# A change to a kernel

A Trainium2 kernel in raw Bass. Each change is traced through the code before it is run; then its result is given, and at the end why.

## The inputs

From the reference program:

~~~python
D_MODEL = 1024
BATCH = 1
SEQ = 512
DEPTH = 2
GRID_W = 64
CTX_LEN = 256
HEAD_DIM = 64
N_Q_HEADS = 8
N_KV_HEADS = 2
GQA_GROUP = N_Q_HEADS // N_KV_HEADS
ATTN_WIDTH = N_Q_HEADS * HEAD_DIM
KV_WIDTH = N_KV_HEADS * HEAD_DIM
CONV_GROUPS = 4
CONV_WIDTH = CONV_GROUPS * 64
CONV_K = 3
FOURIER_GROUPS = 4
FOURIER_GROUP_DIM = 64
FOURIER_WIDTH = FOURIER_GROUPS * FOURIER_GROUP_DIM
N_BRANCHES = 3
D_FF = 4 * D_MODEL
Q_BLOCK = 128
ROPE_THETA = 10000.0
ROPE_HALF = HEAD_DIM // 2
EPS = 1e-6
N_MOD = 6
OFF_B = 0
OFF_C = OFF_B + CONV_WIDTH
OFF_X = OFF_C + CONV_WIDTH
OFF_F = OFF_X + CONV_WIDTH
OFF_Q = OFF_F + FOURIER_WIDTH
OFF_K = OFF_Q + ATTN_WIDTH
OFF_V = OFF_K + KV_WIDTH
OFF_G = OFF_V + KV_WIDTH
IN_WIDTH = OFF_G + N_BRANCHES * D_MODEL
N_EVEN = (DEPTH + 1) // 2
N_ODD = DEPTH // 2
CONF_WIDTH = D_MODEL // 2
CONF_KERNEL = 31
LRU_WIDTH = D_MODEL // 2
LRU_HEADS = 8
LRU_HEAD_DIM = LRU_WIDTH // LRU_HEADS
LRU_CONV = 4
LRU_C = 8.0
AB_OUT = CONF_WIDTH + LRU_WIDTH
def setup_inputs(seed=0):
    out = dict(first_inputs(seed))
    for name, value in second_inputs(seed + 1).items():
        if name != "x":
            out[name + "_2"] = value
    return out
def setup_inputs(seed=0):
    import zlib
    import numpy as np
    out = dict(_drawn_inputs(seed))
    spreads = {}
    factors = {'ctx': 2.874,
     'g_q': 8.0,
     'g_k': 8.0,
     'conf_ln_b_2': 3.896,
     'lru_b_a_2': 22.341,
     'lru_b_x_2': 8.0}
    for name, (base, spread) in spreads.items():
        noise = np.random.default_rng([zlib.crc32(name.encode()), seed]).standard_normal(out[name].shape)
        drawn = base * np.exp(spread * noise) if base else spread * noise
        out[name] = __import__('jax').numpy.asarray(drawn.astype(out[name].dtype))
    for name, factor in factors.items():
        out[name] = (out[name] * factor).astype(out[name].dtype)
    return out
~~~

## The kernel

This version passes the check below. Parts that the changes do not touch are left out, as marked.

~~~python
from contextlib import ExitStack
import numpy as np
import concourse.bass as bass
from concourse import mybir
F32 = mybir.dt.float32
F32R = mybir.dt.float32r
ALU = mybir.AluOpType
ACT = mybir.ActivationFunctionType
AX_X = mybir.AxisListType.X
P = 128
D = 1024
KB = D // P
SEQ = 512
CTX = 256
# ... lines 15 to 22 left out
TILE = KB * P
LEAD = 3
# ... lines 25 to 31 left out
MOD_AT = tuple(u for u in range(60) for _ in range(2 if u % 16 == 4 else 1))
MOD_BUFFERS = 3
# ... lines 34 to 116 left out
def stream_tiles(w):
    out = []
    def cols(m, first, n):
        part = m[:, first:first + n * P].reshape(KB, P, n, P)
# ... lines 121 to 129 left out
    def mix(length):
# ... lines 131 to 137 left out
        for i in range(0, rows.shape[1], TILE):
            t = np.zeros((P, TILE), np.float32)
            part = rows[:, i:i + TILE]
            t[:, :part.shape[1]] = part
            out.append(t)
    def fill(layer, stream):
        w_in, of = w["w_in"][layer], HALF_GROUPS[layer, stream][0]
        for kind, i in fill_tiles(layer, stream):
            if kind == "gate":
                cols(w_in, 14 * P + i % 2 * D + M_ORDER[i // 2] * P, 1)
            elif kind == "mod":
                part = w["w_mod"][of][i % 2 * 512:(i % 2 + 1) * 512, i // 2 * 256:(i // 2 + 1) * 256]
                out.append(part.reshape(4, P, 256).transpose(1, 0, 2).reshape(P, TILE))
# ... lines 151 to 154 left out
    def lru_gates():
        t = np.zeros((P, 2, 4, P), np.float32)
        for i, name in enumerate(("lru_w_a_2", "lru_w_x_2")):
# ... lines 158 to 161 left out
    def ffn(gate, up, down):
        for first, n in FFN_GROUPS:
# ... lines 164 to 166 left out
            for m in range(KB):
                t = np.zeros((P, TILE), np.float32)
                part = down[first * P:(first + n) * P, m * P:(m + 1) * P]
                t[:, :n * P] = part.reshape(n, P, P).transpose(1, 0, 2).reshape(P, n * P)
                out.append(t)
    for kind, layer, stream, at in plan()[0]:
# ... lines 173 to 177 left out
        elif kind == "front":
            for block in FRONT:
                if block == "dft":
                    dft()
                elif block == "mix":
                    mix(SEQ if stream == "main" else CTX)
# ... lines 184 to 270 left out
def shape_tables():
# ... lines 272 to 274 left out
    for g in range(2):
        s = slice(g * HEAD, (g + 1) * HEAD)
# ... lines 277 to 285 left out
class Counts:
    def __init__(self):
        self.n, self.i, self.per, self.at = {}, None, {}, {}
    def now(self, sem, more=0):
        n = self.n.get(id(sem), 0) + more
        if self.i is not None and id(sem) in self.per:
            return self.i * self.per[id(sem)] + n
        assert self.i is None or n - more == self.at.get(id(sem), 0), "a count that changes in a loop"
# ... lines 294 to 306 left out
def build(nc, ws, vecs, mats, ropes, x_in, ctx_in, bv_in, out, upto=None):
    steps, n_tiles = plan()
    if upto is not None:
        n_tiles = steps[upto][3]
        steps = steps[:upto]
    with ExitStack() as stack:
        def sb(name, shape, dt=F32):
            return stack.enter_context(nc.sbuf_tensor(name, shape, dt))
        def sem(name):
            return stack.enter_context(nc.semaphore(name))
        raw = sb("raw", [P, R, TILE])
        w_hi = sb("w_hi", [P, R, TILE], F32R)
        w_lo = sb("w_lo", [P, R, TILE], F32R)
        x = sb("x", [P, KB, SEQ])
        xc = sb("xc", [P, KB, CTX])
        h_hi = sb("h_hi", [P, KB, SEQ], F32R)
        h_lo = sb("h_lo", [P, KB, SEQ], F32R)
        y_hi = sb("y_hi", [P, KB, SEQ], F32R)
        y_lo = sb("y_lo", [P, KB, SEQ], F32R)
        z = sb("z", [P, 16, SEQ])
        kv = sb("kv", [P, 12, SEQ], F32R)
        scr = sb("scr", [P, 4, SEQ])
        vec = sb("vec", [P, N_VCOL])
        mat = sb("mat", [P, 4 * P])
        mod = sb("mod", [P, DEPTH, N_MOD * KB, 2])
        gain = sb("gain", [P, DEPTH, 2, 2, KB])
        c_act = sb("c_act", [P, 16])
        c_parts = sb("c_parts", [P, KB, 4], F32R)
        pair = sb("pair", [4, 2])
        mx = sb("mx", [P, 2, 4], F32R)
        small = sb("small", [P, 64])
        eps = sb("eps", [P, 1])
        decay = sb("decay", [P, 4])
        unused_root = sb("unused_root", [P, 1])
        unused_exp = sb("unused_exp", [P, 1])
        ones_r = sb("ones_r", [P, P], F32R)
        ident_r = sb("ident_r", [P, P], F32R)
        head_pick = sb("head_pick", [P, P])
        v_bias = sb("v_bias", [P, 8])
        o_bias = sb("o_bias", [P, 8])
        half_b = sb("half_b", [P, 8])
        half_ba = sb("half_ba", [P, 4])
        half_bx = sb("half_bx", [P, 4])
        half_decay = sb("half_decay", [P, 4])
        bank = [stack.enter_context(nc.psum_tensor(f"bank{i}", [P, SEQ], F32)) for i in range(4, 8)]
        ring = stack.enter_context(nc.psum_tensor("ring", [P, R, SEQ], F32))
        ones, ident, head_ones, causal = (mat[:, i * P:(i + 1) * P] for i in range(4))
        kvf = kv[:, :, :].rearrange("p a b -> p (a b)")
        nk = SEQ + CTX
        k_pair = kvf[:, 0:2 * nk].rearrange("p (g k) -> p g k", g=2)
        k_one = kvf[:, 2 * nk:4 * nk].rearrange("p (g k) -> p g k", g=2)
        v_hi = kvf[:, 4 * nk:6 * nk].rearrange("p (k g d) -> p k g d", k=KT_ALL, g=2)
# ... lines 359 to 362 left out
        gate_rows = slice(32, 40)
        row = (xv[gate_rows, 2, :], xv[gate_rows, 3, :])
        one_row = slice(0, 1)
# ... lines 366 to 388 left out
        t_ready = sem("t_ready")
        hi_ready = sem("hi_ready")
# ... lines 391 to 474 left out
        s_rstd = sem("rstd_ready")
# ... lines 476 to 491 left out
        def length(stream):
            return SEQ if stream == "main" else CTX
# ... lines 494 to 503 left out
        x_total = z[:, 0:2, CTX:]
        def x_square(k):
            return x_total if k == 0 else z[:, 2 + 2 * (k % 2):4 + 2 * (k % 2), CTX:]
        def summed(kind, layer, stream):
            return kind in ("roots", "norm2", "post_mix", "post_ffn") or (kind, layer) == ("pre_mix", 0)
        def first_roots(stream):
            return small[:, 56:60] if stream == "main" else small[:, 60:64]
        first_main = first_roots("main")
        CTX_BLOCKS = {**{56 + k: (k,) for k in range(6)}, 62: (6, 7)}
        CTX_LOWS = {**{57 + k: (k,) for k in range(5)}, 62: (5, 6), 63: (7,)}
        def ctx_normed(k):
            return z[:, k // 2 % 2, k % 2 * CTX:(k % 2 + 1) * CTX]
        def ctx_shift(k):
            return mod[:, 1, k:k + 1, 1:2].rearrange("p a b -> p (a b)")
        CTX_K, ctx_k_square = Z_B, z[:, Z_B + 1, :CTX]
        def summed_at(kind, layer, stream):
            return 0 if (kind, layer, stream) == ("roots", 0, "ctx") else 2
        root_cols, rstd_cols = small[:, 48:52], small[:, 52:56]
# ... lines 522 to 530 left out
        class Fill:
            def __init__(self, layer, stream, first, shares):
# ... lines 533 to 540 left out
                for t, (kind, i) in enumerate(self.tiles):
# ... lines 542 to 547 left out
                    if due is not None and (kind == "gate" or t == len(self.tiles) - 1):
# ... lines 549 to 604 left out
        def square_at(k, first, last=None):
# ... lines 606 to 618 left out
        def grouped(eng, n, first, body, C, per=None, size=R):
# ... lines 620 to 640 left out
        def _(sp):
# ... lines 642 to 668 left out
            for t in range(mid, end):
                load(t, ws[t], t - R + 1)
                for tile in range(N_MOD * KB):
                    before = MOD_AT[mod_last(*divmod(tile - MOD_BUFFERS, KB))] if tile >= MOD_BUFFERS else -LEAD - R
                    if t == max(mid, ff_main + before + LEAD + R):
                        mod_load(tile)
            last = n_tiles // R * R
# ... lines 676 to 683 left out
        def _(act):
# ... lines 685 to 852 left out
            def residual_parts(i, first, gain):
                begun(first)
                for k in range(KB):
                    act.wait_ge(s_x, C.next(s_x))
                    nc.scalar.activation(h_hi[:, k, :], x[:, k, :], ACT.Copy, scale=v(gain, k)).then_inc(hi_ready, 1)
# ... lines 858 to 903 left out
            def row_sent(h):
                if h == 7:
                    act.wait_ge(s_gated, 1)
                act.dma_start(row_of(h), row[0][h:h + 1, :].unsqueeze(1).to_broadcast([1, P, SEQ])).then_inc(s_row_at[h % 2], 16)
# ... lines 908 to 967 left out
            def step(ins):
                ins.then_inc(act_own, 1)
                act.wait_ge(act_own, C.next(act_own))
# ... lines 971 to 1064 left out
            def first_mod(first):
# ... lines 1066 to 1069 left out
                for k in range(KB):
                    nc.scalar.activation(xc_squares[:, k * CTX:(k + 1) * CTX], xc[:, k, :], ACT.Square).then_inc(s_xc_sq, 1)
# ... lines 1072 to 1164 left out
            def attention(layer, stream, first):
# ... lines 1166 to 1189 left out
                def unnormed(h):
                    b, s = h // 2, slice(h % 2 * HEAD, (h % 2 + 1) * HEAD)
# ... lines 1192 to 1264 left out
            def merge(layer, stream, first):
# ... lines 1266 to 1279 left out
                for j in range(4):
                    split(first + KB + j)
                    for m in (2 * j, 2 * j + 1):
                        act.wait_ge(t_ready, C.next(t_ready))
                        nc.scalar.activation(h_hi[:, m, :T], z[:, m, :T], ACT.Copy, scale=0.5).then_inc(hi_ready, 1)
            def ff(layer, stream, first):
# ... lines 1286 to 1296 left out
                for u in range(64):
                    body(first + u, u, 0)
                    for k in CTX_BLOCKS.get(u, ()):
                        if k == 0:
                            done(first + 55)
                        upper(1, lambda _: ctx_normed(k), lambda _: h_hi[:, k, :CTX], lambda _: ctx_shift(k))
            def kv_norm1(first):
# ... lines 1304 to 1308 left out
                nc.scalar.activation(ctx_k_square, ring[:, first % R, :CTX], ACT.Square).then_inc(sq_ready, 1)
                nc.scalar.activation(z[:, CTX_K, :CTX], ring[:, first % R, :CTX], ACT.Copy, scale=v("gk1")).then_inc(evac, 1)
                norm(1, "main", first, 0)
                done(first + 1)
                nc.scalar.activation(z[:, 13, :CTX], ring[:, (first + 1) % R, :CTX], ACT.Copy).then_inc(evac, 1)
                split(first + 1)
            def kv_tail():
                head_roots(0, CTX, C.now(ss_ready))
# ... lines 1317 to 1323 left out
            step(nc.scalar.activation(small[:, 0:4], lam, ACT.Abs))
            nc.scalar.activation(small[:, 4:8], small[:, 0:4], ACT.Exp, scale=-1.0).then_inc(s_lam, 1)
            for n, (kind, layer, stream, first) in enumerate(steps):
# ... lines 1327 to 1363 left out
                    ff(layer, stream, first)
        @block.tensor
        def _(pe):
            C = Counts()
            def three(o, a_hi, a_lo, b_hi, b_lo, start, stop):
                nc.tensor.matmul(o, a_hi, b_hi, start=start, stop=False)
                nc.tensor.matmul(o, a_hi, b_lo, start=False, stop=False)
                return nc.tensor.matmul(o, a_lo, b_hi, start=False, stop=stop)
            def ready(c, off=0):
                pe.wait_ge(w_ready, off + (c + 1))
                pe.wait_ge(post, off + (c + 1))
            def w(c, k, n=P):
                return w_hi[:, c % R, k * n:(k + 1) * n], w_lo[:, c % R, k * n:(k + 1) * n]
            def product(c, T, a_hi, a_lo, blocks=range(KB), o=None, last=True, first_k=0, before=None):
                o = ring[:, c % R, :T] if o is None else o
                for n, k in enumerate(blocks):
                    if before:
                        before(k)
                    m = three(o, *w(c, k), a_hi[:, k, :T], a_lo[:, k, :T], n == 0, n == len(blocks) - 1)
                if last:
                    m.then_inc(tile_done, 1)
            def abreast(c, n, T, k0, off=0):
                for u in range(n):
                    ready(c + u, off)
                for k in range(KB):
                    if k0 is not None:
                        pe.wait_ge(lo_ready, k0 + k + 1)
                    for u in range(n):
                        m = three(ring[:, (c + u) % R, :T], *w(c + u, k), h_hi[:, k, :T], h_lo[:, k, :T], k == 0, k == KB - 1)
                        if k == KB - 1:
                            m.then_inc(tile_done, 1)
            def sums(n, T, lhs, ps):
# ... lines 1396 to 1412 left out
            def x_spread():
                pe.wait_ge(s_x_rstd, 1)
                for tt in range(SEQ // P):
                    m = nc.tensor.matmul(bank[3][:, tt * P:(tt + 1) * P], first_main[:, tt:tt + 1].to_broadcast([P, P]),
                                         ident, start=True, stop=True)
# ... lines 1418 to 1429 left out
            def spread_rstd(T, spread):
                pe.wait_ge(s_rstd, C.next(s_rstd))
                for tt in range(T // P):
                    m = nc.tensor.matmul(spread[:, tt * P:(tt + 1) * P], rstd_cols[:, tt:tt + 1].to_broadcast([P, P]),
                                         ident, start=True, stop=True)
# ... lines 1435 to 1437 left out
            def first_mod():
                def columns(i):
                    pe.wait_ge(s_first_rows, 2 * (2 - i))
                    for j in range(KB):
                        m = nc.tensor.matmul(first_columns(i)[:, j, :], first_rows(i)[:, j // 4, j % 4 * P:(j % 4 + 1) * P],
                                             ident[0:2, 0:2], start=True, stop=True)
                    m.then_inc(s_first_cols, 1)
                pe.wait_ge(s_silu, 1)
                for t in range(FIRST):
# ... lines 1447 to 1452 left out
                    if t == KB + 2:
# ... lines 1454 to 1456 left out
                        column_sums(CTX, True, 0)
                        C.next(root_ready, CTX // P)
                        nc.tensor.matmul(bias_columns, bias_rows, ident[0:8, 0:8], start=True, stop=True)
                    if t == KB + 3:
                        columns(1)
                    if t == KB + 4:
                        spread_rstd(CTX, bank[0])
# ... lines 1464 to 1471 left out
            def v_turned(stream, at_post):
                T = length(stream)
                pe.wait_ge(post, at_post)
                for tt in range(T // P):
                    s = slice(tt * P, (tt + 1) * P)
                    m = nc.tensor.matmul(bank[3][:, s], z[:, 13, s], ident, start=True, stop=True)
# ... lines 1478 to 1486 left out
            def head_spread(n, T, qn0):
                pe.wait_ge(s_head_rows, C.next(s_head_rows))
                if n >= 2:
                    pe.wait_ge(s_qn, qn0 + n - 1)
                for tt in range(T // P):
                    t = slice(tt * P, (tt + 1) * P)
                    m = nc.tensor.matmul(bank[1 + n % 2][:, t], scr[:, 0, t], ident, start=True, stop=True)
                m.then_inc(s_rspread, 1)
            def kv_norm1(first):
                k0 = C.now(lo_ready)
                C.next(lo_ready, KB)
                ready(first)
                product(first, CTX, h_hi, h_lo, before=blocks_ready(k0))
                column_sums(SEQ, True, 2)
                C.next(root_ready, SEQ // P)
                ready(first + 1)
                product(first + 1, CTX, h_hi, h_lo)
                spread_rstd(SEQ, bank[0])
            def kv_tail(first):
                pe.wait_ge(sq_ready, C.next(sq_ready))
                for tt in range(CTX // P):
                    m = nc.tensor.matmul(bank[0][:, 2 * tt:2 * tt + 2], ctx_k_square[:, tt * P:(tt + 1) * P],
                                         head_ones[:, 0:P:HEAD], start=True, stop=True)
                m.then_inc(ss_ready, 1)
                C.next(root_ready)
                v_turned("ctx", first + R)
                C.next(lo_ready)
            def front(layer, stream, first):
                T, nf = length(stream), mix_tiles(stream)
                k0, qn0 = C.now(lo_ready), C.now(s_qn) + (1 if layer else 0)
                C.next(lo_ready, KB)
                def z_tile(c, before=None):
                    ready(c)
                    product(c, T, h_hi, h_lo, before=before)
# ... lines 1521 to 1524 left out
                if layer:
                    head_spread(0, CTX, 0)
# ... lines 1527 to 1531 left out
                for tt in range(T // P):
                    s = slice(tt * P, (tt + 1) * P)
                    for fb in range(2):
                        m = three(bank[tt][:, fb * 256:(fb + 1) * 256], y_hi[:, 2 + fb, s], y_lo[:, 2 + fb, s],
# ... lines 1536 to 1541 left out
                for parity in range(2):
# ... lines 1543 to 1546 left out
                    for fb in range(2):
                        for idx in range(2 * nkt):
                            cs, kt = divmod(idx, nkt)
                            a = slice(fb * 256 + cs * P, fb * 256 + (cs + 1) * P)
                            b = 4 + parity * nkt + kt
                            m = three(bank[fb][:, parity * half:(parity + 1) * half], y_hi[:, b, a], y_lo[:, b, a],
# ... lines 1553 to 1578 left out
                product(c + 8, T, h_hi, h_lo, o=bank[2][:, :T])
            def attention(layer, stream, first):
# ... lines 1581 to 1597 left out
                def fill(i):
                    for t, k in fl.share(i):
# ... lines 1600 to 1602 left out
                        if kind == "gate":
                            if k == 0:
                                bank_free(job)
                            m = three(fl.bank(job), *w(c, k), h_hi[:, k, :T], h_lo[:, k, :T], k == 0, k == 7)
                        elif kind == "branch":
# ... lines 1608 to 1612 left out
                            m = three(fl.bank(job + k // 2), *w(c, k), y_hi[:, b, :T], y_lo[:, b, :T],
# ... lines 1614 to 1633 left out
                def scores(h, qt):
# ... lines 1635 to 1640 left out
                    q = slice(qt * P, (qt + 1) * P)
# ... lines 1642 to 1649 left out
                def max_row(h):
# ... lines 1651 to 1653 left out
                    for qt in range(nq):
                        m = nc.tensor.matmul(bank[2 + h % 2][0:1, qt * P:(qt + 1) * P],
                                             mx[:, h % 2, qt:qt + 1], ident_r[:, :], start=True, stop=True)
                    m.then_inc(s_mrow, 1)
                def score_t(h, n):
# ... lines 1659 to 1664 left out
                    keys = slice(kts[n] * P, (kts[n] + 1) * P)
# ... lines 1666 to 1668 left out
                def values(h, n):
# ... lines 1670 to 1673 left out
                    m = three(bank[2 + h % 2][:, :T], v_hi[:, kts[n], g, :], v_lo[:, kts[n], g, :],
# ... lines 1675 to 1795 left out
            def ab(first):
# ... lines 1797 to 1817 left out
                for b in range(4):
                    pe.wait_ge(s_ci_lo, b + 1)
                    for n, back in enumerate(PE_TAPS):
# ... lines 1821 to 1823 left out
                        s = slice(PAD - back, PAD - back + SEQ)
                        m = three(bank[b][:, :], *w(c, j), cin_hi[:, b, s], cin_lo[:, b, s], n == 0,
# ... lines 1826 to 1833 left out
                def mixed(n, blocks):
                    c = first + AB_TILES + n
                    for k in blocks:
                        if k < 4:
                            pe.wait_ge(s_conf_lo, k + 1)
                        m = three(ring[:, c % R, :], *w(c, k), y_hi[:, k, :], y_lo[:, k, :], k == 4, k == 3)
# ... lines 1840 to 1858 left out
                for tt in range(4):
                    m = nc.tensor.matmul(bank[2][:, tt * P:(tt + 1) * P], rstd_cols[:, tt:tt + 1].to_broadcast([P, P]),
                                         ident, start=True, stop=True)
# ... lines 1862 to 1869 left out
            def last_norm(first, spread):
                keep_warm(first, WARM_POST[0])
                for part in range(2):
                    pe.wait_ge(s_acc, C.next(s_acc))
                    for tt in range(4):
                        m = nc.tensor.matmul(bank[tt][:, 0:1], scr[:, 2 + part, tt * P:(tt + 1) * P], ones[:, 0:1],
                                             start=not part, stop=bool(part))
# ... lines 1877 to 1882 left out
            def mixed_norm(layer, first):
                for part in range(2):
                    if part:
# ... lines 1886 to 1888 left out
                    for tt in range(4):
                        m = nc.tensor.matmul(bank[tt][:, 0:1], scr[:, 2 + part, tt * P:(tt + 1) * P], ones[:, 0:1],
                                             start=not part, stop=bool(part))
# ... lines 1892 to 1896 left out
            def four_abreast(first):
                k0 = C.now(lo_ready)
                C.next(lo_ready, KB)
                def block(u, k):
                    c = first + u
                    m = three(ring[:, c % R, :], *w(c, k), h_hi[:, k, :], h_lo[:, k, :], k == 0, k == KB - 1)
# ... lines 1903 to 1914 left out
            def deferred_spread():
                pe.wait_ge(s_rstd, C.next(s_rstd))
                for tt in range(4):
                    m = nc.tensor.matmul(bank[0][:, tt * P:(tt + 1) * P], rstd_cols[:, tt:tt + 1].to_broadcast([P, P]),
                                         ident, start=True, stop=True)
                m.then_inc(s_h_spread, 1)
            def ml_in(first):
# ... lines 1922 to 1924 left out
                for u in range(4, 10):
                    ready(first + u)
                    product(first + u, SEQ, h_hi, h_lo)
                    if u == 4:
                        deferred_spread()
                    if u == 7:
                        pe.wait_ge(s_row, C.next(s_row))
                        for tt in range(4):
                            m = nc.tensor.matmul(bank[0][:, tt * 8:tt * 8 + 8], xv[0:8, 3, tt * P:(tt + 1) * P],
                                                 ident[0:8, 0:8], start=True, stop=True)
                        m.then_inc(s_col, 1)
            def ffn(layer, first):
                four_abreast(first)
                for u in range(4, FFN_TILES):
# ... lines 1939 to 1941 left out
                    if pos < 2 * n:
                        product(c, SEQ, h_hi, h_lo)
# ... lines 1944 to 1952 left out
                    product(c, SEQ, y_hi, y_lo, range(n), before=hidden)
            def mlstm(first):
# ... lines 1955 to 1957 left out
                def v_turned(h):
                    if h:
                        pe.wait_ge(s_gate_read, gate0 + 2 * h - 1)
                    for tt in range(4):
                        s = slice(tt * P, (tt + 1) * P)
                        m = nc.tensor.matmul(turned_bank(h)[:, s], z[:, 15, s], ident, start=True, stop=True)
                    m.then_inc(s_turned, 1)
                def fill(h, steps):
                    for s in steps:
# ... lines 1967 to 1978 left out
                        m = three(fill_bank(h, t % 2), *w(c, k), y_hi[:, k, :], y_lo[:, k, :], k == 0, k == 7)
                        if k == 7:
                            m.then_inc(tile_done, 1)
                def score_t(h, n):
# ... lines 1983 to 1989 left out
                    keys, o = slice(n * P, (n + 1) * P), ring[:, k % 2, n * P:]
# ... lines 1991 to 1993 left out
                def values(h, n):
# ... lines 1995 to 2004 left out
                    vb, vc = 2 * n + h // 4, slice(h % 4 * P, (h % 4 + 1) * P)
                    j = slice(n * P, SEQ)
                    three(ring[:, 2, j], h_hi[:, vb, vc], h_lo[:, vb, vc], kv[:, b, j], kv[:, b + 1, j], n == 0, n == 3)
                    nc.tensor.matmul(bank[3][0:32, j], ones_r[:, 0:32], kv[:, b, j], start=n == 0, stop=False)
                    nc.tensor.matmul(bank[3][0:32, j], ones_r[:, 0:32], kv[:, b + 1, j], start=False, stop=n == 3)\
                        .then_inc(s_pv, 1)
                def total(h):
                    pe.wait_ge(s_den_sq, h + 1)
                    for tt in range(4):
                        m = nc.tensor.matmul(bank[1][:, 4 * h + tt:4 * h + tt + 1],
                                             xv[:, h % 2, tt * P:(tt + 1) * P], ones[:, 0:1], start=True, stop=True)
                    m.then_inc(s_total, 1)
                def rstd_spread(h):
                    for tt in range(4):
                        m = nc.tensor.matmul(bank[2 * (h % 2)][:, tt * P:(tt + 1) * P],
                                             small[:, 4 * h + tt:4 * h + tt + 1].to_broadcast([P, P]), ident,
                                             start=True, stop=True)
                    m.then_inc(s_rspread, 1)
                st0, p0 = C.now(s_st), C.now(s_p)
                score_t(0, 0)
                score_t(0, 1)
                pe.wait_ge(post, first + R)
                for h in range(N_HEADS):
                    more = h + 1 < N_HEADS
                    for n in range(4):
                        if h + n == 0:
                            fill(0, range(2))
                            score_t(0, 2)
                            pe.wait_ge(s_v_first, 1)
                            v_turned(0)
# ... lines 2035 to 2054 left out
                        if n == 1 and not more:
                            pe.wait_ge(s_rstd, C.next(s_rstd))
# ... lines 2057 to 2069 left out
                for k in range(KB):
                    if k + 2 == N_HEADS - 2:
                        pe.wait_ge(s_rstd, C.next(s_rstd))
# ... lines 2073 to 2076 left out
                    for u in range(2):
                        m = three(ring[:, (c + u) % R, :], *w(c + u, k), y_hi[:, k, :], y_lo[:, k, :], k == 0, k == KB - 1)
# ... lines 2079 to 2083 left out
            for kind, layer, stream, first in steps:
# ... lines 2085 to 2110 left out
                elif kind == "mix_out":
                    for c in range(first + (2 if layer else 4), first + KB):
                        ready(c)
                        product(c, SEQ, y_hi, y_lo)
# ... lines 2115 to 2123 left out
        def _(dve):
            C = Counts()
            def step(ins, sem=dve_own):
                ins.then_inc(sem, 1)
                dve.wait_ge(sem, C.next(sem))
            def issue(ins, sem=dve_own):
                ins.then_inc(sem, 1)
                return C.next(sem)
# ... lines 2132 to 2136 left out
            def f(ap):
                return ap.bitcast(F32)
            def lower_w(c, off=0):
# ... lines 2140 to 2144 left out
                nc.vector.tensor_tensor(w_lo[:, u, :], raw[:, u, :], f(w_hi[:, u, :]), ALU.subtract).then_inc(w_ready, 1)
            def lower(n, src, dst, hi, bias=None, before=None):
                if before:
                    before(0)
                for k in range(n):
                    if before and k + 1 < n:
                        before(k + 1)
                    dve.wait_ge(hi_ready, C.next(hi_ready))
                    step(nc.vector.scalar_tensor_tensor(dst(k), src(k), bias(k) if bias else 0.0, f(hi(k)),
                                                   ALU.add, ALU.subtract), lo_ready)
            def both(src, hi, lo):
                step(nc.vector.tensor_copy(hi, src))
                step(nc.vector.tensor_tensor(lo, src, f(hi), ALU.subtract), lo_ready)
            def norm(layer, stream, part):
                T, src, s = length(stream), x_of(stream), int(stream == "ctx")
                normed_parts(T, src, lambda k: gain[:, layer, part // 3, s, k:k + 1],
                             lambda k: mod[:, layer, part * KB + k, s:s + 1], None if part else first_main if (layer, stream) == (0, "main") else first_roots(stream),
                             None if part or (layer, stream) != (0, "ctx") else first_shift)
            def column_rstd(T, kept=None):
                if kept is None:
                    dve.wait_ge(root_ready, C.next(root_ready, T // P))
                elif kept is first_main:
# ... lines 2167 to 2170 left out
                roots = root_cols if kept is None else kept
                nc.vector.reciprocal(rstd_cols[:, :T // P], roots[:, :T // P]).then_inc(s_rstd, 1)
                C.next(s_rstd)
# ... lines 2174 to 2182 left out
            def normed_parts(T, src, gain_of, shift_of=None, kept=None, shift_made=None):
                column_rstd(T, kept)
                rstd = bank[3 if kept is first_main else 0]
                l0 = C.now(lo_ready)
                for k in range(KB + 1):
                    if k < KB:
                        if k >= 4:
                            dve.wait_ge(lo_ready, l0 + k - 3)
                        if k == 2 and kept is first_main:
# ... lines 2192 to 2197 left out
                    if k:
                        n = k - 1
                        dve.wait_ge(hi_ready, C.next(hi_ready))
                        nc.vector.scalar_tensor_tensor(h_lo[:, n, :T], scr[:, n % 4, :T], shift_of(n) if shift_of else 0.0,
                                                       f(h_hi[:, n, :T]), ALU.add, ALU.subtract).then_inc(lo_ready, 1)
# ... lines 2203 to 2212 left out
            def xc_square_sum():
                dve.wait_ge(s_xc_sq, KB)
                n = 2 * SEQ
                while n >= CTX:
                    o = scr[:, 0, :CTX] if n == CTX else xc_squares[:, 0:n]
# ... lines 2218 to 2255 left out
            def head_rstds(n, T):
                w = 2 * (T // P)
                dve.wait_ge(root_ready, C.next(root_ready))
                nc.vector.reciprocal(head_rstd(n, w), head_root(n, w)).then_inc(s_head_rstd, 1)
# ... lines 2260 to 2360 left out
            def query_parts(h, T):
# ... lines 2362 to 2365 left out
                nc.vector.tensor_tensor(y_lo[0:HEAD, slot, :T], z[s, Z_Q + b, :T], f(y_hi[s, slot, :T]),
                                        ALU.subtract).then_inc(s_q, 1)
                C.next(s_q, 2)
            def attention(layer, stream, first):
# ... lines 2370 to 2410 left out
                def parts():
# ... lines 2412 to 2416 left out
                    nc.vector.tensor_tensor(y_lo[:, b, :T], src, f(y_hi[:, b, :T]), ALU.subtract).then_inc(s_p, 1)
# ... lines 2418 to 2474 left out
            def merge(stream, first):
# ... lines 2476 to 2494 left out
                lower(4, lambda k: z[:, Z_Q + k, :T], lambda k: y_lo[:, 4 + k, :T], lambda k: y_hi[:, 4 + k, :T],
                      before=normed)
# ... lines 2497 to 2526 left out
            def ff(layer, stream, first):
                T = length(stream)
                def mod_step(u):
                    for n in range(len(MOD_STEPS)):
                        if MOD_AT[n] == u:
# ... lines 2532 to 2538 left out
                            else:
                                dve.wait_ge(s_mod_read, n - 1 if i < 2 else n)
                                ins = nc.vector.scalar_tensor_tensor(o, mod_weights(tile), c_col, o, ALU.mult, ALU.add)
# ... lines 2542 to 2545 left out
                    if u == 50:
                        dve.wait_ge(root_ready, C.now(root_ready))
                        nc.vector.reciprocal(rstd_cols[:, :CTX // P], first_roots("ctx")[:, :CTX // P]).then_inc(s_rstd, 1)
# ... lines 2549 to 2551 left out
                    blocks, lows = CTX_BLOCKS.get(u, ()), CTX_LOWS.get(u, ())
# ... lines 2553 to 2624 left out
            def ab(first):
                def lower_tile(n):
                    lower_w(first + n)
                def recurrent(b):
                    dve.wait_ge(post, first + b + 1 + R)
                    o = xv[:, b, :]
                    for back in range(4):
# ... lines 2632 to 2634 left out
                        else:
                            ins = nc.vector.scalar_tensor_tensor(o[:, back:], z[:, 8 + b, 0:SEQ - back], w_col,
# ... lines 2637 to 2654 left out
                def taps(b, start, stop):
                    o = z[:, 4 + b, :]
                    for n in range(start, stop):
# ... lines 2658 to 2662 left out
                        else:
                            dve.wait_ge(dve_own, written[b])
                            ins = nc.vector.scalar_tensor_tensor(o[:, back:], z[:, b, 0:SEQ - back], w_col, o[:, back:],
# ... lines 2666 to 2775 left out
                nc.vector.reciprocal(rstd_cols, root_cols).then_inc(s_ln_rstd, 1)
                dve.wait_ge(s_ln_spread, 1)
                for b in range(5):
# ... lines 2779 to 2782 left out
                    if b:
                        dve.wait_ge(s_conf_hi, b)
                        nc.vector.tensor_tensor(y_lo[:, b - 1, :], z[:, 3 + b, :], f(y_hi[:, b - 1, :]), ALU.subtract)\
                            .then_inc(s_conf_lo, 1)
                C.next(post, AB_TILES)
            def residual_parts(i, first, mixed, gain):
                column_rstd(SEQ)
                for k in range(KB + 2):
                    if k < KB:
                        scaled = issue(nc.vector.scalar_tensor_tensor(z[:, k, :], z[:, k, :], v(mixed, k), bank[0][:, :],
                                                                      ALU.mult, ALU.mult))
                    if 1 <= k <= KB:
                        dve.wait_ge(hi_ready, C.next(hi_ready))
                        nc.vector.scalar_tensor_tensor(h_lo[:, k - 1, :], x[:, k - 1, :], v(gain, k - 1),
                                                       f(h_hi[:, k - 1, :]), ALU.mult, ALU.subtract).then_inc(lo_ready, 1)
# ... lines 2798 to 2811 left out
            def ffn(layer, first):
# ... lines 2813 to 2817 left out
                nc.vector.reciprocal(rstd_cols[:, :], root_cols[:, :]).then_inc(s_rstd, 1)
                C.next(s_rstd)
# ... lines 2820 to 2824 left out
                def gated(m, up, last):
# ... lines 2826 to 2830 left out
                    step(nc.vector.tensor_tensor(y_lo[:, m, :], t, f(y_hi[:, m, :]), ALU.subtract), last)
# ... lines 2832 to 2835 left out
                for u in range(4, FFN_TILES):
# ... lines 2837 to 2843 left out
                    if pos < 2 * n and pos % 2 == 0:
                        issue(nc.vector.tensor_tensor(scr[:, m % 2, :], o, h_rstd, ALU.mult), post)
# ... lines 2846 to 2859 left out
            def query_key_parts(h):
                b, lo0 = 4 * (h % 2), h % 2 * HEAD
                s, other = slice(lo0, lo0 + HEAD), slice(HEAD - lo0, P - lo0)
                dve.wait_ge(s_qk_hi, C.next(s_qk_hi, 4))
                issue(nc.vector.tensor_tensor(kv[0:HEAD, b + 1, :], z[s, h // 2, :], f(kv[s, b, :]), ALU.subtract), s_q)
                issue(nc.vector.scalar_tensor_tensor(kv[other, b + 2, :], z[s, 4 + h // 2, :], HEAD ** -0.5,
                                                     f(kv[s, b + 2, :]), ALU.mult, ALU.subtract), s_q)
            def diagonal(h, n, prod0=0):
# ... lines 2868 to 2871 left out
                j = slice(n * P, (n + 1) * P)
                issue(nc.vector.tensor_tensor(scr[:, n % 2, j], row_of(h)[:, j], causal, ALU.add), s_diag)
            def ml_in(first):
# ... lines 2875 to 2880 left out
                nc.vector.reciprocal(rstd_cols[:, :], root_cols[:, :]).then_inc(s_rstd, 1)
                C.next(s_rstd)
# ... lines 2883 to 2888 left out
                def scaled(u):
                    done(first + u)
                    issue(nc.vector.tensor_tensor(projected(u), ring[:, (first + u) % R, :], h_rstd, ALU.mult), post)
# ... lines 2892 to 2897 left out
                def low(k):
                    dve.wait_ge(hi_ready, C.next(hi_ready))
                    issue(nc.vector.tensor_tensor(y_lo[:, k, :], renormed(k), f(y_hi[:, k, :]), ALU.subtract), lo_ready)
# ... lines 2901 to 2925 left out
                step(nc.vector.tensor_copy(small[:, 0:32], bank[0][:, 0:32]), s_col)
# ... lines 2927 to 2933 left out
            def gate_rows_made():
# ... lines 2935 to 2937 left out
                step(nc.vector.scalar_tensor_tensor(scr[0:8, 2, :], low[:, 0, :], 0.0, low[:, 1, :],
                                                    ALU.min, ALU.subtract))
                step(nc.vector.tensor_tensor_scan(run, scr[0:8, 2, :], scr[0:8, 3, :], 0.0, ALU.add, ALU.add))
                step(nc.vector.tensor_tensor(xv[0:8, 3, :], g, run, ALU.subtract))
                step(nc.vector.tensor_tensor_scan(scr[0:8, 2, :], scr[0:8, 3, :], xv[0:8, 3, :], 0.0, ALU.add, ALU.max))
                step(nc.vector.tensor_scalar(row[0], scr[0:8, 2, :], -1.0, None, ALU.mult))
                step(nc.vector.scalar_tensor_tensor(row[1], scr[0:8, 2, :], -1.0, run, ALU.mult, ALU.subtract))
                dve.sem_inc(s_row, 1)
            def mlstm(first):
                prod0 = C.now(s_prod)
                def weights(h, n):
# ... lines 2949 to 2953 left out
                    j = slice(n * P, SEQ)
                    issue(nc.vector.tensor_tensor(scr[:, 2 + k % 2, j], ring[:, k % 2, j], scr[:, n % 2, j], ALU.mult),
                          s_prod)
                def lower_part(h, n):
                    dve.wait_ge(s_prod_hi, C.next(s_prod_hi))
                    k, j = 4 * h + n, slice(n * P, SEQ)
                    b = 8 + 2 * (k % 2)
                    issue(nc.vector.tensor_tensor(kv[:, b + 1, j], scr[:, 2 + k % 2, j], f(kv[:, b, j]), ALU.subtract), s_p)
                def numerator(h):
# ... lines 2963 to 2969 left out
                    issue(nc.vector.scalar_tensor_tensor(head_out(h), z[:, 8 + h, :], 1.0, ring[:, 2, :],
                                                         ALU.add, ALU.mult), s_gated)
                def denominator(h):
                    step(nc.vector.scalar_tensor_tensor(den_row, den_row, float(P * EPS), den_row, ALU.mult, ALU.mult))
                    sq = xv[one_row, h % 2, :]
                    issue(nc.vector.tensor_tensor(sq, sq, den_row, ALU.add), s_den_sq)
                def v_lower(h):
                    dve.wait_ge(hi_ready, C.next(hi_ready))
                    issue(nc.vector.tensor_tensor(v_parts(h_lo, h), turned_bank(h).rearrange("p (t d) -> p t d", d=P),
                                                  f(v_parts(h_hi, h)), ALU.subtract), s_fill_read)
                def fill(h, n):
                    if h == 7 and n > 1:
                        return
                    if n % 2 == 0:
                        lower_w(first + 2 * h + n // 2)
                    if n == 3:
                        v_lower(h + 1)
                def rstds(a, b):
                    dve.wait_ge(root_ready, C.next(root_ready))
                    issue(nc.vector.reciprocal(small[:, 4 * a:4 * b], small[:, 32 + 4 * a:32 + 4 * b]), s_rstd)
                def normed(n):
                    dve.wait_ge(s_rspread, C.next(s_rspread))
                    if n == 1:
                        dve.wait_ge(s_gated, N_HEADS)
                    o = head_out(n)
                    nc.vector.scalar_tensor_tensor(o, o, v("head_g", n), bank[2 * (n % 2)][:, :], ALU.mult, ALU.mult)\
                        .then_inc(s_normed, 1)
                p0, gate0 = C.now(s_p), C.now(s_gate_read)
                weights(0, 0)
                for k in range(4 * N_HEADS):
                    h, n = divmod(k, 4)
                    if n == 1:
                        lower_part(h, n)
                    if k + 1 < 4 * N_HEADS:
# ... lines 3004 to 3025 left out
                for n in range(1, N_HEADS + 1):
# ... lines 3027 to 3029 left out
                    issue(nc.vector.tensor_tensor(y_lo[:, n - 1, :], head_out(n - 1), f(y_hi[:, n - 1, :]),
                                                  ALU.subtract), lo_ready)
# ... lines 3032 to 3045 left out
            step(nc.vector.tensor_tensor(pair[:, :], ident[0:4, 0:2], ident[0:4, 2:4], ALU.add), consts)
            step(nc.vector.tensor_copy(ones_r[:, :], ones))
            step(nc.vector.tensor_copy(ident_r[:, :], ident))
            for g in range(2):
                step(nc.vector.tensor_tensor(head_pick[:, g * HEAD:(g + 1) * HEAD],
                                             ident[:, 32 * g:32 * g + 1].to_broadcast([P, HEAD]),
                                             ident[:, HEAD + 32 * g:HEAD + 32 * g + 1].to_broadcast([P, HEAD]), ALU.add))
# ... lines 3053 to 3055 left out
            e_, r_, q_, a_ = (small[:, i:i + 4] for i in (4, 8, 12, 16))
            step(nc.vector.tensor_scalar(r_, e_, 2.0, None, ALU.add))
            step(nc.vector.reciprocal(r_, r_))
# ... lines 3059 to 3072 left out
            for kind, layer, stream, first in steps:
# ... lines 3074 to 3078 left out
                elif kind == "norm1" and (layer, stream) == (0, "ctx"):
                    dve.wait_ge(root_ready, C.next(root_ready, CTX // P))
# ... lines 3081 to 3086 left out
                elif kind == "norm2":
                    if stream == "ctx":
                        dve.wait_ge(s_x_root, 1)
                        nc.vector.reciprocal(first_main, first_main).then_inc(s_x_rstd, 1)
# ... lines 3091 to 3135 left out
~~~

## The check

Each version is built for the chip and then run in the instruction-level simulator with its race detector on. The run must end, and the outputs must be finite and agree with the reference within bounds. A version can fail by a data race, a semaphore race, a deadlock, NaN or inf, wrong values, a read of memory that it has not written, or a refusal by the build. The simulator fills memory that was never written with NaN and refuses most reads of bytes that still belong to an earlier tile.

## Change 1, to the kernel above

~~~diff
--- before.py
+++ after.py
@@ -1374,12 +1374,12 @@
                 pe.wait_ge(post, off + (c + 1))
             def w(c, k, n=P):
                 return w_hi[:, c % R, k * n:(k + 1) * n], w_lo[:, c % R, k * n:(k + 1) * n]
-            def product(c, T, a_hi, a_lo, blocks=range(KB), o=None, last=True, first_k=0, before=None):
+            def product(c, T, a_hi, a_lo, blocks=range(KB), o=None, last=True, before=None, from_block=0, whole=None):
                 o = ring[:, c % R, :T] if o is None else o
-                for n, k in enumerate(blocks):
+                for n, k in enumerate(blocks, from_block):
                     if before:
                         before(k)
-                    m = three(o, *w(c, k), a_hi[:, k, :T], a_lo[:, k, :T], n == 0, n == len(blocks) - 1)
+                    m = three(o, *w(c, k), a_hi[:, k, :T], a_lo[:, k, :T], n == 0, n == (whole or len(blocks)) - 1)
                 if last:
                     m.then_inc(tile_done, 1)
             def abreast(c, n, T, k0, off=0):
@@ -1500,8 +1500,9 @@
                 column_sums(SEQ, True, 2)
                 C.next(root_ready, SEQ // P)
                 ready(first + 1)
-                product(first + 1, CTX, h_hi, h_lo)
+                product(first + 1, CTX, h_hi, h_lo, range(3), last=False, whole=KB)
                 spread_rstd(SEQ, bank[0])
+                product(first + 1, CTX, h_hi, h_lo, range(3, KB), from_block=3, whole=KB)
             def kv_tail(first):
                 pe.wait_ge(sq_ready, C.next(sq_ready))
                 for tt in range(CTX // P):
~~~

### Trace

1. The hunks in order.
   - Hunk 1: `product` drops `first_k`, which its printed body never used. It gains `from_block` and `whole`. These move the start/stop flags on PSUM slot `ring[:, c % R, :T]`.
   - Hunk 2: `kv_norm1` on PE splits the product of tile `first + 1` into blocks 0..2 and 3..7. `spread_rstd(SEQ, bank[0])` now stands between the parts. This touches `ring`, `bank[0]`, `h_hi`, `h_lo`, `s_rstd`, the spread's semaphore and `tile_done`.

2. Do the flags still form one accumulation group?
   - Part one: `enumerate(range(3), 0)` gives (n,k) = (0,0), (1,1), (2,2). Start is true at n=0. Stop tests n == 7 and never holds.
   - Part two: `enumerate(range(3, 8), 3)` gives (3,3) to (7,7). Start is never true. Stop is true at n=7, and only on the last of the three matmuls.
   - That is one start, 24 matmuls and one stop, as before.

3. Do other callers change?
   - With the defaults, `n` counts from 0 and `whole or len(blocks)` is `len(blocks)`.
   - The ffn call with `range(n), before=hidden` keeps its flags.
   - The printed callers use keywords for `o` and `before`, and none passes `first_k`. Calls on left-out lines cannot be checked.

4. Does the spread break the open group?
   - It writes `bank[0]` with start=True. The Trainium skill's PSUM page says such a matmul clears bits only in its own 2 KiB bank, on the quadrants it writes.
   - `ring` is `[P, R, SEQ]` fp32, so each slot is one 2 KiB bank. It is a separate tensor from `bank[0]`. The partial sum survives.

5. Is `tile_done` still right? `last=False` suppresses the first increment, and the second call increments once after block 7. The count that stands for tile `first + 1` is reached only when all the blocks are complete. This closes.

6. Can the earlier `s_rstd` wait deadlock?
   - `spread_rstd` begins with `pe.wait_ge(s_rstd, C.next(s_rstd))`, now before blocks 3..7.
   - ACT runs `norm(1, "main", first, 0)` before `done(first + 1)`, so its printed order does not need the second tile to reach the norm.
   - The column sums that feed the roots precede the wait on PE.
   - The DVE body of this step is left out, so a wait there on tile `first + 1` is unseen. No cycle shows in the printed lines.

7. Are the operands of part two ready? The first product used `before=blocks_ready(k0)` for all eight blocks, and `ready(first + 1)` precedes part one. Both `h` halves and the weights were therefore written before these reads.

8. Are the operands of part two still held?
   - They are `h_hi[:, 3..7, :256]` and `h_lo[:, 3..7, :256]`, the context values; ff wrote those in `h_hi` through `upper(1, ..., h_hi[:, k, :CTX], ...)`.
   - The main norm reuses the same tensors. In DVE `normed_parts` the rstd comes from `bank[0]`. For each block DVE waits for `hi_ready`, then writes `h_lo[:, n, :T]` with T=512, reading `f(h_hi[:, n, :T])`. ACT makes that `h_hi` block.
   - Columns 0..255 of every block overlap the context operands.

9. Which edge kept those writes behind the reads?
   - Before the change, PE issued all 24 matmuls of `first + 1` and then the spread. The tensor engine page says matmuls complete in program order, so the spread's completion covered every read of `h`.
   - Now the spread covers the first product and blocks 0..2 of the second.
   - Block 0: ACT's write follows the spread, hence follows the PE read at k=0. Blocks 1 and 2 are ordered likewise.
   - Block 3: PE reads it after the spread, while DVE may fill `scr[:, 3, :]` and ACT may write `h_hi[:, 3, :]`. Nothing printed makes either wait for this matmul.
   - Block 7: the same holds. DVE's wait `lo_ready >= l0 + k - 3` orders the scratch slots only, and PE does not signal it.

10. Does another wait restore the edge?
    - ACT's `done(first + 1)` covers block 7, but it comes after `norm(...)` in program order. It cannot hold back the norm's own writes.
    - `norm` is passed `first`, not `first + 1`. The earlier squares and `evac` belong to tile `first`.
    - The bodies of ACT `norm` and DVE `kv_norm1` are left out. A wait hidden there is possible but not shown.

11. Does execution time close the gap? The 15 remaining matmul steps race a chain from PE through DVE and ACT. Blocks may be read in time, but arrival by speed is not an order, and engines are ordered only through semaphores.

12. Ranking: flags, banks and counts close. The fault expected first is a write-after-read race on `h_hi[:, 3:8, :256]`, followed by `h_lo`, between PE's second part and the main norm's parts. Wrong values would be the consequence only if timing let the writes win. The forecast is a data race, with the unseen norm waits as the remaining doubt.

Verdict before the run: it fails with a data race (chance of passing: 22 in 100).

### Result

The version failed with a data race.

~~~text
RaceCondition: Single-core race (core 0)
WRITE(h_hi) without proper synchronization with prior op READ(h_hi) which is PE instruction #6889, but this WRITE is only synchronized with PE instructions through #6886.
Prior Instruction I-10963 :  PE Matmult out=[dt.float32@ring_set+1024:[[2048, 128], [1, 256]]] in=[dt.float32r@h_hi_set+1536:[[4096, 128], [1, 256]], dt.float32r@w_lo_set+2432:[[4096, 128], [1, 128]]] start_tensor_calc=False stop_tensor_calc=False tile_size=(128, 128) tile_position=(0, 0) 
Current Instruction I-2207 : ACT Activation wait:S[t_ready]>=68 out=[dt.float32r@h_hi_set+1536:[[4096, 128], [1, 512]]] in=[dt.float32@scr_set+1536:[[2048, 128], [1, 512]], dt.float32@mod_set+102:[[192, 128], [1, 1]], 1, 0] func=ActivationFunctionType.Identity  update:S[hi_ready]++1
~~~

## Why change 1 failed

Another version passed the same check. Against the failing version (the hunks that bear on the fault; 3 others are left out):

~~~diff
--- before.py
+++ after.py
@@ -1374,12 +1376,12 @@
                 pe.wait_ge(post, off + (c + 1))
             def w(c, k, n=P):
                 return w_hi[:, c % R, k * n:(k + 1) * n], w_lo[:, c % R, k * n:(k + 1) * n]
-            def product(c, T, a_hi, a_lo, blocks=range(KB), o=None, last=True, before=None, from_block=0, whole=None):
+            def product(c, T, a_hi, a_lo, blocks=range(KB), o=None, last=True, first_k=0, before=None):
                 o = ring[:, c % R, :T] if o is None else o
-                for n, k in enumerate(blocks, from_block):
+                for n, k in enumerate(blocks):
                     if before:
                         before(k)
-                    m = three(o, *w(c, k), a_hi[:, k, :T], a_lo[:, k, :T], n == 0, n == (whole or len(blocks)) - 1)
+                    m = three(o, *w(c, k), a_hi[:, k, :T], a_lo[:, k, :T], n == 0, n == len(blocks) - 1)
                 if last:
                     m.then_inc(tile_done, 1)
             def abreast(c, n, T, k0, off=0):
@@ -1500,9 +1502,8 @@
                 column_sums(SEQ, True, 2)
                 C.next(root_ready, SEQ // P)
                 ready(first + 1)
-                product(first + 1, CTX, h_hi, h_lo, range(3), last=False, whole=KB)
+                product(first + 1, CTX, h_hi, h_lo)
                 spread_rstd(SEQ, bank[0])
-                product(first + 1, CTX, h_hi, h_lo, range(3, KB), from_block=3, whole=KB)
             def kv_tail(first):
                 pe.wait_ge(sq_ready, C.next(sq_ready))
                 for tt in range(CTX // P):
~~~

The rule comes from a skill page: engines run in parallel and only semaphores order them. The message applies it.

In `kv_norm1`, the change puts `spread_rstd(SEQ, bank[0])` before `product(first + 1, ..., range(3, KB), from_block=3, whole=KB)`. The spread's completion lets DVE `normed_parts` scale blocks, and ACT then overwrites `h_hi`.

Offsets: in `h_hi`, 1536 = 3 × 512, block 3. In `w_lo`, 2432 = 2 × 1024 + 3 × 128, slot 2, block 3, matching `ring` 1024 = 2 × 512. So #6889 is block 3's third matmul, `a_lo, b_hi`. #6886 is three matmuls earlier, which fits the spread's last matmul. On ACT, `mod` offset 102 = 96 + 2 × 3 is layer 1, block 3, main. Its wait `t_ready>=68` reaches PE only through #6886. Blocks 0 to 2 precede the spread, so they are covered.

The repair restores the whole `product(first + 1, CTX, h_hi, h_lo)` before the spread. Matmuls complete in program order, so the spread again vouches for every `h` read. This cures the missing edge. The restored `product` signature only goes with it.

The hazard is real on a chip too: PE could read main-stream values into the context projection. Whether the write would win in time is not run.

The trace in hindsight. Step 9 decided it: the spread covers the `h` reads of blocks 0 to 2 only, and block 3 is the first uncovered, exactly the message's pair. Recounted: 24 matmuls in the group, 15 after the spread, stop at n = 7, overlap of columns 0 to 255. Step 5's count for `done(first + 1)` and step 10's doubt about ACT `norm` and DVE `kv_norm1` rested on left-out lines. The result settles the second: no hidden wait restores the edge for `h_hi` block 3. The same race on `h_lo` and on later blocks, named in steps 9 and 12, is likely but not run; the passing version has none of it, since all those reads again precede the spread.

To carry over. When matmuls are moved past one whose semaphore starts another engine's work, list the buffers they read and check whether that work overwrites them; the old position may have been their only write-after-read guard.
